# A change to a kernel

A Trainium2 kernel in raw Bass. Each change is traced through the code before it is run; then its result is given, and at the end why.

## The inputs

From the reference program:

~~~python
D_MODEL = 1024
BATCH = 1
SEQ = 1024
DEPTH = 1
ATTN_HEADS = 8
ATTN_KV_GROUPS = 2
HEAD_DIM = 64
IDX_HEADS = 4
IDX_DIM = 64
TOPK_MAX = 256
Q_BLOCK = 128
NUM_BUCKETS = 32
MAX_DISTANCE = 128
HGRN_HEADS = 4
HGRN_DIM = 128
HGRN_CHUNK = 64
CONV_W = 512
CONV_K = 3
D_FF = 4 * D_MODEL
ATTN_W = ATTN_HEADS * HEAD_DIM
KV_W = ATTN_KV_GROUPS * HEAD_DIM
HGRN_W = HGRN_HEADS * HGRN_DIM
N_BRANCH = 3
EPS = 1e-6
SPLITS = (ATTN_W, KV_W, KV_W,
          IDX_HEADS * IDX_DIM, IDX_DIM, IDX_HEADS,
          HGRN_W, HGRN_W, HGRN_W, HGRN_W,
          CONV_W, CONV_W, CONV_W,
          N_BRANCH * D_MODEL)
D_IN_PROJ = sum(SPLITS)
MLA_HEADS = 4
QK_NOPE_DIM = 128
QK_ROPE_DIM = 64
QK_DIM = QK_NOPE_DIM + QK_ROPE_DIM
V_HEAD_DIM = 128
Q_LORA_RANK = 512
KV_LORA_RANK = 256
MLA_WIDTH = MLA_HEADS * V_HEAD_DIM
ROPE_THETA = 10000.0
POOL_WINDOWS = (2, 4, 8, 16)
POOL_GROUPS = len(POOL_WINDOWS)
POOL_WIDTH = D_MODEL - MLA_WIDTH
POOL_GROUP_DIM = POOL_WIDTH // POOL_GROUPS
def setup_inputs(seed=0):
    out = dict(first_inputs(seed))
    for name, value in second_inputs(seed + 1).items():
        if name != "x":
            out[name + "_2"] = value
    return out
def setup_inputs(seed=0):
    import zlib
    import numpy as np
    out = dict(_drawn_inputs(seed))
    spreads = {}
    factors = {'q_norm_g': 8.0,
     'k_norm_g': 8.0,
     'hgrn_norm_g': 8.0,
     'ln_mlp_g': 3.107,
     'q_norm_g_2': 8.0,
     'kv_norm_g_2': 8.0,
     'ln_b_2': 2.87}
    for name, (base, spread) in spreads.items():
        noise = np.random.default_rng([zlib.crc32(name.encode()), seed]).standard_normal(out[name].shape)
        drawn = base * np.exp(spread * noise) if base else spread * noise
        out[name] = __import__('jax').numpy.asarray(drawn.astype(out[name].dtype))
    for name, factor in factors.items():
        out[name] = (out[name] * factor).astype(out[name].dtype)
    return out
~~~

## The kernel

This version passes the check below. Parts that the changes do not touch are left out, as marked.

~~~python
from contextlib import ExitStack
import numpy as np
import concourse.bass as bass
from concourse import mybir
F32 = mybir.dt.float32
F32R = mybir.dt.float32r
I32 = mybir.dt.int32
ACT = mybir.ActivationFunctionType
ALU = mybir.AluOpType
AX = mybir.AxisListType
P = 128
S = 1024
D = 1024
NT = D // P
NB = S // P
# ... lines 16 to 21 left out
HG_HEADS = 4
LEVELS = 7
CONV_T = 4
# ... lines 25 to 33 left out
N_QK, N_CONV, N_HG, N_GATE = 9, 12, 16, 24
# ... lines 35 to 43 left out
FIRST = {}
# ... lines 45 to 58 left out
def shape_constants():
# ... lines 60 to 94 left out
    masks = np.zeros((P, LEVELS + 1, P), np.int32)
    for lv in range(LEVELS):
        m = 64 >> lv
        same = (i[:, None] // (2 * m)) == (i[None, :] // (2 * m))
        masks[:, lv, :] = same & ((i[:, None] // m) % 2 == 0) & ((i[None, :] // m) % 2 == 1)
    masks[:, LEVELS, :] = np.eye(P, dtype=np.int32)
# ... lines 101 to 103 left out
for _name, _w in (("ln_mix", 8), ("ln_mlp", 8), ("hg_norm", 1), ("q_norm", 1), ("k_norm", 1), ("conv", 12),
                  ("pool_scale", 4), ("q_norm_2", 4), ("kv_norm_2", 2), ("ln_g", 8), ("ln_b", 8)):
    SMALL[_name] = (_c, _w)
    _c += _w
N_SMALL = _c
def attention_uses(st, heads):
    uses, n = [("qk", st, 0)], NB * heads
    for i in range(n + 3):
        uses += [("qk", st, i + 1)] * (i + 1 < n)
# ... lines 113 to 123 stand in the diff
def misc_plan():
    uses = [("stat", "x"), "iwT"]
    uses += [("idx", b, h) for b in range(2, NB) for h in range(IDX_HEADS)]
    uses += ["vT"] + [("bias", h) for h in range(HEADS)]
    uses += [key for key in GATE_PHASE if key[0] != "G"]
    uses += attention_uses(0, HEADS)
    uses += ["ss1"]
    uses += [("pool", g) for g in range(4)]
    uses += [("stat", "xq"), ("stat", "xkv"), ("swap", 0), ("swap", 1), ("swap", 2)]
    uses += [("v2T", h) for h in range(MLA_HEADS)]
    uses += attention_uses(1, MLA_HEADS)
    uses += ["mu", ("stat", "var")]
    plan, ready, free = {}, [0, 0], [0, 0]
    for m, key in enumerate(uses):
        s = m % 2
        ready[s] += not (isinstance(key, tuple) and key[0] == "stat")
# ... lines 140 to 142 left out
STATS = [("x", NT)] + [(("qk", j), 1) for j in range(5)] + [(("hg", h), 1) for h in range(HG_HEADS)]
STATS += [("xq", 4), ("xkv", 2), ("var", NT)]
STAT_BASE, STAT_NO = {}, {}
_c = 0
for _i, (_k, _w) in enumerate(STATS):
    STAT_BASE[_k], STAT_NO[_k] = _c, _i
    _c += _w
def build(nc, t):
    with ExitStack() as ctx:
        BASE = 16512
        MISC = misc_plan()
        def sem(name):
            return ctx.enter_context(nc.semaphore(name))
        def at(name, kb, shape, dt=F32):
            return nc.alloc_sbuf_tensor_at(name, shape, dt, offset=BASE + int(kb * 1024))
# ... lines 158 to 165 left out
        V1 = at("V1", 152, [P, NB, P])
# ... lines 167 to 171 left out
        iw = at("iw", 195, [P, NB, IDX_HEADS])
# ... lines 173 to 175 left out
        hmask = at("hmask", 195.5, [P, LEVELS + 1, P], I32)
        rstd = at("rstd", 199.5, [P, S])
        assert 184 * 1024 + N_CST * 4 <= 194.5 * 1024 and N_SMALL * 4 <= 512
        hq = at("hq", 88, [P, 4, S])
        hG = at("hG", 104, [P, S])
        hk = at("hk", 108, [P, S])
        hE = at("hE", 112, [P, 2, S])
        hW = at("hW", 120, [P, 2, S])
        hattn = at("hattn", 128, [P, NB, P])
        hiT = at("hiT", 132, [P, NB, P])
        hkT = at("hkT", 136, [P, NB, P])
# ... lines 187 to 192 stand in the diff
        ysp = at("ysp", 24, [P, 12, 2, S], F32R)
        gates = at("gates", 120, [P, 2, 3, S])
        prod = at("prod", 144, [P, 2, S])
        mixed = at("mixed", 152, [P, NT, S])
        xB = at("xB", 88, [P, NT, S])
        tmpn = at("tmpn", 158, [P, 2, S])
# ... lines 199 to 227 left out
        proj = nc.dram_tensor("proj", (N_CONV + N_HG + N_GATE, P, S), F32, kind="Internal").ap()
        ydram = nc.dram_tensor("ydram", (8, P, S), F32, kind="Internal").ap()
        att_dram = nc.dram_tensor("att_dram", (P, 5 * S), F32, kind="Internal").ap()
        pen_dram = nc.dram_tensor("pen_dram", (P, 4608), F32, kind="Internal").ap()
        skew = nc.dram_tensor("skew", (HEADS, P, 384), F32, kind="Internal")
# ... lines 233 to 241 left out
        spilled = [sem(f"spilled{i}") for i in range(4)]
        squares = sem("squares")
        squares_used = sem("squares_used")
        rstd_ok = sem("rstd_ok")
# ... lines 246 to 257 left out
        toep_in = sem("toep_in")
        parked = sem("parked")
        att_in = sem("att_in")
        pen_in = sem("pen_in")
        gate_ok = sem("gate_ok")
        ss_sq = sem("ss_sq")
# ... lines 264 to 271 stand in the diff
        hk_ok = sem("hk_ok")
        expo = sem("expo")
        decay = sem("decay")
        weighted = sem("weighted")
        hfin = sem("hfin")
        l_ok = sem("l_ok")
# ... lines 278 to 301 left out
        def SM(name, j=0):
            a = SMALL[name][0]
            return small[:, a + j:a + j + 1]
        EPSV = C("rope")[:, 1:2]
        LNEPSV = C("rope")[:, 2:3]
        def mpair(key):
            return pair[2 + MISC[key][0]]
        def wait_ready(eng, key):
            s, r, _ = MISC[key]
            eng.wait_ge(ready[s], r)
        def wait_done(eng, key):
            s, _, f = MISC[key]
            eng.wait_ge(free[s], f + 1)
# ... lines 315 to 320 left out
        def F(key):
            return free[MISC[key][0]]
# ... lines 323 to 334 left out
        def _(sp):
            def load_units(name, first, count, kt):
                src = t[name]
                def body(n, par, hn, rel):
                    if isinstance(n, int) and n < 2:
                        pass
                    else:
                        sp.wait_ge(w_split, n - 1)
                    row = src[rel, :, :] if isinstance(rel, int) else \
                        src[bass.ds(rel, 1), :, :].rearrange("a p n -> p (a n)")
                    sp.dma_start(raw[:, par, 0:kt * P], row).then_inc(w_in[par], 16)
                units(sp, first, count, 2, body)
            sp.dma_start(cst[:, :], t["cst"]).then_inc(consts_in, 16)
            sp.dma_start(small[:, :], t["small"]).then_inc(consts_in, 16)
            sp.dma_start(rb[:, :], t["rel_bias"]).then_inc(consts_in, 16)
            sp.dma_start(hmask[:, :, :].rearrange("p a b -> p (a b)"), t["masks"]).then_inc(consts_in, 16)
            for j in range(NT):
                sp.dma_start(X0[:, j, :], t["xT"][j * P:(j + 1) * P, :]).then_inc(x_in[0], 16)
# ... lines 353 to 359 stand in the diff
                src = bass.AP(skew, h * P * 384 + 127, [[383, P], [1, 256]])
                sp.dma_start(toep[:, h, :], src).then_inc(toep_in, 16)
            for k in range(8):
                if k >= 2:
                    sp.wait_ge(lo_ok, NT + 4 + k - 1)
                sp.dma_start(sq[:, k % 2, :], ydram[k]).then_inc(yin_in[k % 2], 16)
            load_units("w_up", FIRST["up"], N_UP, 4)
            sp.wait_ge(mixed_ok, NT)
            for j in range(NT):
                sp.dma_start(xB[:, j, :], t["xT"][j * P:(j + 1) * P, :]).then_inc(x_in[1], 16)
# ... lines 370 to 375 left out
            for k in range(NT):
                sp.wait_ge(fin_ok, k + 1)
                sp.dma_start(t["outT"][k * P:(k + 1) * P, :], fin[:, k % 2, :]).then_inc(fin_out[k % 2], 16)
            for k in range(2):
                sp.wait_ge(fin_out[k], 16 * (NT // 2))
        @block.gpsimd
        def _(pool):
            def split_units(first, count, kt):
                def body(n, par, hn, rel):
# ... lines 385 to 391 left out
                    nc.gpsimd.tensor_tensor(w_lo[:, par, 0:w], raw[:, par, 0:w],
                                            w_hi[:, par, 0:w].bitcast(F32), ALU.subtract).then_inc(w_split, 1)
# ... lines 394 to 403 left out
        def _(pe):
# ... lines 405 to 434 left out
            def stat(key, name, srcs_n):
                base = STAT_BASE[key]
                wait_room(pe, stat_key(key))
                for k in range(srcs_n):
                    c = base + k
                    pe.wait_ge(squares, c + 1)
# ... lines 441 to 476 left out
            transposes("vT", lambda c: att[:, 8, c * P:(c + 1) * P], NB)
            for h in range(HEADS):
                key = ("bias", h)
                wait_room(pe, key)
                nc.tensor.matmul(mpair(key)[:, 0:384], rb[:, h:h + 1].broadcast_to([BUCKETS, P]),
                                 C("bucket", BUCKETS), start=True, stop=True).then_inc(R(key), 1)
            products(N_QK, N_CONV + N_HG, 8, hA, lA, 4)
            n = N_IN - N_GATE
            for key in GATE_PHASE:
                h = key[1] if len(key) > 1 else None
                if key[0] == "G":
                    product(n, n % 2, n // 2, 8, hA, lA)
                    n += 1
                elif key[:2] == ("stat", "qk"):
                    stat(("qk", key[2]), "mean64", 1)
# ... lines 492 to 498 stand in the diff
                    if lv < LEVELS:
                        pe.wait_ge(weighted, h * (LEVELS + 1) + lv + 1)
                        ks, qs = hW[:, lv % 2, :], hW[:, lv % 2, :]
                    else:
                        pe.wait_ge(hk_ok, h + 1)
                        ks, qs = hk[:, :], hq[:, 0, :]
                    wait_room(pe, key)
                    for c in range(NB):
                        cc = slice(c * P, (c + 1) * P)
                        mm = nc.tensor.matmul(mpair(key)[:, cc], ks[:, cc], qs[:, cc], start=True, stop=True)
                    mm.then_inc(R(key), 1)
                elif key[0] == "kT":
                    pe.wait_ge(weighted, (h + 1) * (LEVELS + 1))
                    transposes(key, lambda c: hW[:, 1, c * P:(c + 1) * P], NB)
                elif key[0] == "dS":
                    wait_done(pe, ("kT", h))
                    wait_done(pe, ("iT", h))
                    wait_room(pe, key)
                    for c in range(NB - 1):
                        mm = nc.tensor.matmul(mpair(key)[:, c * P:(c + 1) * P], hkT[:, c, :], hiT[:, c, :],
                                              start=True, stop=True)
                    mm.then_inc(R(key), 1)
                elif key[0] == "o":
                    wait_done(pe, ("dS", h))
                    wait_done(pe, ("lv", h, LEVELS))
                    wait_done(pe, ("lv", h, LEVELS - 1))
                    pe.wait_ge(hfin, h + 1)
# ... lines 526 to 533 left out
            def attention(st, heads, dv, buf, logits, values, i0, b0):
                N = NB * heads
                def qk(i):
                    key = ("qk", st, i)
                    wait_room(pe, key)
                    logits(i // heads, i % heads, mpair(key)).then_inc(R(key), 1)
# ... lines 540 to 645 left out
            for r in range(3):
                key = ("swap", r)
                src = qr[:, r, :] if r < 2 else kr[:, :]
# ... lines 649 to 681 left out
        def _(act):
            steps = [0]
            def step(ins):
                steps[0] += 1
                ins.then_inc(act_step, 1)
                act.wait_ge(act_step, steps[0])
            def stat(key, srcs, room, eps=EPSV, src_ok=None):
                base = STAT_BASE[key]
                mk = stat_key(key)
                for k, src in enumerate(srcs):
# ... lines 692 to 696 left out
                    nc.scalar.activation(sq[:, c % 2, :], src, ACT.Square).then_inc(squares, 1)
                act.wait_ge(squares_used, base + len(srcs))
                root(mk, room, eps)
            def root(mk, room, eps):
                if room:
                    act.wait_ge(*room)
                nc.scalar.activation(rstd[:, :], mpair(mk)[:, :], ACT.Ln, bias=eps).then_inc(F(mk), 1)
                wait_done(act, mk)
                nc.scalar.activation(rstd[:, :], rstd[:, :], ACT.Exp, scale=-0.5).then_inc(rstd_ok, 1)
# ... lines 706 to 714 left out
            def read_unit(n, par, hn, dst, func):
                act.wait_ge(unit_mm, n + 1)
                nc.scalar.activation(dst, pair[par][:, :], func).then_inc(unit_out[par], 1)
            for n in range(N_QK):
# ... lines 719 to 724 left out
                if n == 2:
                    c = 0
                    for b in range(2, NB):
                        for h in range(IDX_HEADS):
# ... lines 729 to 732 left out
                            nc.scalar.activation(sq[:, c % 2, 0:w], mpair(("idx", b, h))[:, 0:w], ACT.Relu) \
                              .then_inc(F(("idx", b, h)), 1)
                            c += 1
            wait_ready(act, "vT")
            nc.scalar.copy(V1[:, :, :].rearrange("p a b -> p (a b)"), mpair("vT")[:, :]).then_inc(F("vT"), 1)
            act.wait_ge(idx_used, 6 * IDX_HEADS)
            for h in range(HEADS):
# ... lines 740 to 743 left out
                nc.scalar.mul(sq[:, h % 2, 0:384], mpair(key)[:, 0:384], float(HD) ** 0.5).then_inc(F(key), 1)
                wait_done(act, key)
                act.dma_start(skew.ap()[h], sq[:, h % 2, 0:384]).then_inc(skew_out, 16)
            def spill(first, quads, funcs, peel):
                def quad(i, q):
                    for s in range(4):
                        n = first + s
                        a = i * 4 + n
                        rel = i * 4 + (n - N_QK)
                        if q != 0:
                            act.wait_ge(spilled[s], (i + (first - N_QK) // 4) * 16)
# ... lines 755 to 757 left out
                        dst = proj[rel, :, :] if isinstance(rel, int) else \
                            proj[bass.ds(rel, 1), :, :].rearrange("a p n -> p (a n)")
                        act.dma_start(dst, stage[:, s, :]).then_inc(spilled[s], 16)
                if peel:
                    quad(0, 0)
                with act.Fori(int(peel), quads) as i:
                    quad(i, None)
# ... lines 765 to 781 stand in the diff
                if key[0] == "G":
                    s = (n - N_QK) % 4
                    act.wait_ge(spilled[s], 16 * ((n - N_QK) // 4))
                    read_unit(n, n % 2, n // 2, stage[:, s, :], ACT.Copy)
                    act.wait_ge(unit_out[n % 2], n // 2 + 1)
                    act.dma_start(proj[n - N_QK], stage[:, s, :]).then_inc(spilled[s], 16)
                    n += 1
                    gates_read += 1
                    if gates_read == 2:
                        act.wait_ge(rstd_used, 5)
                        act.dma_start(att_dram, att[:, 3:8, :].rearrange("p a b -> p (a b)")) \
                           .then_inc(parked, 16)
                        act.dma_start(pen_dram, pen[:, :]).then_inc(parked, 16)
                        for s in range(4):
# ... lines 796 to 806 stand in the diff
                elif key[0] == "stat":
                    h = key[2]
# ... lines 809 to 831 stand in the diff
                elif key[0] == "kT":
# ... lines 833 to 838 stand in the diff
                N = NB * heads
                for i in range(N + 1):
                    if i < N:
                        w = n_keys(st, i // heads)
                        act.wait_ge(nm_ok, i0 + i + 1)
                        if i >= 2:
                            act.wait_ge(pT_ps, i0 + i - 1)
                        nc.scalar.activation(buf["Pm"][:, i % 2, 0:w], buf["L"][:, i % 2, 0:w], ACT.Exp,
                                             bias=tiny[:, 12 + i % 4:13 + i % 4],
# ... lines 848 to 855 left out
            for b in (NB - 2, NB - 1):
# ... lines 857 to 897 left out
            def high_x(n, par, hn, rel):
                act.wait_ge(unit_out[par], hn + 1)
                dst, src = tile(actA, rel, 0), tile(xB, rel)
                nc.scalar.copy(dst, src).then_inc(hi_ok, 1)
# ... lines 902 to 930 left out
            for h in range(MLA_HEADS):
# ... lines 932 to 935 left out
                nc.scalar.copy(V2[:, :, h * P:(h + 1) * P],
                               mpair(key)[:, :].rearrange("p (a b) -> p a b", b=P)).then_inc(F(key), 1)
# ... lines 938 to 944 left out
        def _(dve):
            steps = [0]
            def step(ins):
                steps[0] += 1
                ins.then_inc(dve_step, 1)
                dve.wait_ge(dve_step, steps[0])
            V = nc.vector
            def low(c, dst, src, hi):
                dve.wait_ge(hi_ok, c + 1)
                V.tensor_tensor(dst, src, hi.bitcast(F32), ALU.subtract).then_inc(lo_ok, 1)
            def norm_split(c0, q0, tiles, gains, tmp, dst):
                for k in range(len(tiles) + 1):
                    if k < len(tiles):
                        if k >= 2:
                            dve.wait_ge(lo_ok, c0 + k - 1)
                        V.scalar_tensor_tensor(tmp[:, k % 2, :], tiles[k], gains[k], rstd[:, :],
                                               ALU.mult, ALU.mult).then_inc(nrm, 1)
# ... lines 962 to 966 left out
            dve.wait_ge(rstd_ok, 1)
            norm_split(0, 0, [X0[:, j, :] for j in range(NT)], [SM("ln_mix", j) for j in range(NT)], tmpn, actA)
            wait_ready(dve, "iwT")
            V.tensor_scalar(iw[:, :, :], mpair("iwT")[:, :].rearrange("p (a b) -> p a b", b=P)[:, :, 64:68],
                            float(IDX_HEADS) ** -0.5 * float(HD) ** -0.5, None, ALU.mult).then_inc(F("iwT"), 1)
# ... lines 972 to 974 left out
            for b in range(2, NB):
                w = P * (b + 1)
                sc = pen[:, off(b):off(b) + w]
                for h in range(IDX_HEADS):
                    wait_done(dve, ("idx", b, h))
                    src = sq[:, c % 2, 0:w]
                    if h == 0:
                        V.tensor_scalar(sc, src, iw[:, b, h:h + 1], None, ALU.mult).then_inc(idx_used, 1)
# ... lines 983 to 988 left out
                step(V.tensor_tensor(sc[:, w - P:w], sc[:, w - P:w], C("causal"), ALU.add))
# ... lines 990 to 993 left out
            for b in range(2, NB):
# ... lines 995 to 1002 left out
                V.tensor_scalar(sc, sc, 2 * FILL, NEG, ALU.is_gt, ALU.mult).then_inc(pen_ok, 1)
            for j in range(5):
                dve.wait_ge(rstd_ok, 2 + j)
                g = SM("q_norm") if j < 4 else SM("k_norm")
                if j == 0:
                    dve.wait_ge(unit_out[0], 5)
                V.scalar_tensor_tensor(att[:, 3 + j, :], att[:, 3 + j, :], g, rstd[:, :],
# ... lines 1010 to 1051 stand in the diff
                                            ALU.min, ALU.subtract))
                dve.wait_ge(hk_raw, h + 1)
# ... lines 1054 to 1064 stand in the diff
                    V.tensor_tensor(wv[:, :, 1, :], v(hq[:, 0, :])[:, :, 1, :], ev[:, :, 1, :], ALU.mult)
                    V.tensor_tensor(wv[:, :, 0, :], v(hk[:, :])[:, :, 0, :], ev[:, :, 0, :],
                                    ALU.mult).then_inc(weighted, 1)
# ... lines 1068 to 1083 stand in the diff
                for c in range(1, NB - 1):
                    ins = V.scalar_tensor_tensor(hS[:, c + 1, :], hS[:, c, :], tiny[:, c:c + 1],
                                                 dS[:, c * P:(c + 1) * P], ALU.mult, ALU.add)
                    if c < NB - 2:
# ... lines 1088 to 1101 stand in the diff
                    if i < N:
                        b, h = i // heads, i % heads
                        w, key = n_keys(st, b), ("qk", st, i)
                        m = mask(b, h)
                        wait_ready(dve, key)
                        if i >= 2:
                            dve.wait_ge(p_ok, i0 + i - 1)
                        V.tensor_tensor_reduce(buf["L"][:, i % 2, 0:w], mpair(key)[:, 0:w], m, scale, -3.0e38,
                                               ALU.add, ALU.max, tiny[:, 8 + i % 4:9 + i % 4]) \
                         .then_inc(F(key), 1)
                        wait_done(dve, key)
                        V.tensor_scalar(tiny[:, 12 + i % 4:13 + i % 4], tiny[:, 8 + i % 4:9 + i % 4], -1.0,
                                        None, ALU.mult).then_inc(nm_ok, 1)
                    if 2 <= i < N + 2:
# ... lines 1116 to 1118 left out
                        step(V.reciprocal(tiny[:, 20 + j % 4:21 + j % 4], tiny[:, 16 + j % 4:17 + j % 4]))
# ... lines 1120 to 1123 left out
                        V.tensor_scalar(buf["O"][:, b % 2, h * dv:(h + 1) * dv], pair[1][:, a:a + dv],
                                        tiny[:, 20 + j % 4:21 + j % 4], None, ALU.mult).then_inc(o_ok, 1)
                    if i >= 4 and (i - 3) % heads == 0:
                        b = (i - 3) // heads - 1
                        key = ("yT", st, b)
                        wait_ready(dve, key)
# ... lines 1130 to 1135 stand in the diff
            for b in (NB - 2, NB - 1):
                wait_done(dve, ("yT", 0, b))
            for k in range(12):
                low(NT + k, ysp[:, k, 1, :], yT[:, k, :] if k < 4 else sq[:, k % 2, :], ysp[:, k, 0, :])
            first = FIRST["up"]
            with dve.Fori(0, 4) as i:
                for jj in range(2):
                    mx = mixed[:, bass.ds(i * 2 + jj, 1), :].rearrange("p a n -> p (a n)")
                    for br in range(3):
                        n = first + 3 * jj + br
# ... lines 1146 to 1149 left out
                        dst = mx if br == 0 else prod[:, br - 1, :]
                        V.tensor_tensor(dst, pair[par][:, :], gates[:, jj, br, :], ALU.mult) \
                         .then_inc(unit_out[par], 1)
                        dve.wait_ge(unit_out[par], hn + 1)
                        if br == 1:
                            V.tensor_tensor(mx, mx, prod[:, 0, :], ALU.add).then_inc(mix_step, 1)
                        if br == 2:
                            dve.wait_ge(mix_step, i * 2 + (jj + 1))
                            V.tensor_tensor(mx, mx, prod[:, 1, :], ALU.add).then_inc(mixed_ok, 1)
# ... lines 1159 to 1163 left out
            def add_x(n, par, hn, rel):
                dve.wait_ge(unit_mm, n + 1)
                x = tile(xB, rel)
                V.tensor_tensor(x, pair[par][:, :], x, ALU.add).then_inc(unit_out[par], 1)
            V.memset(prod[:, 1, :], 0.0).then_inc(ss_sum, 1)
            def add_x_square(n, par, hn, rel):
# ... lines 1170 to 1172 left out
                V.tensor_tensor(prod[:, 0, :], x, x, ALU.mult).then_inc(ss_sq, 1)
                dve.wait_ge(ss_sq, rel + 1)
                dve.wait_ge(ss_sum, rel + 1)
                V.tensor_tensor(prod[:, 1, :], prod[:, 1, :], prod[:, 0, :], ALU.add).then_inc(ss_sum, 1)
# ... lines 1177 to 1180 left out
            dve.wait_ge(rstd_ok, 11)
# ... lines 1182 to 1185 left out
            for g in range(N_GROUP):
# ... lines 1187 to 1189 left out
                def split_u(n, par, hn, rel):
                    c = n - (FIRST["mlp"] + 8 * g)
                    dve.wait_ge(relu_ok, c + 1)
                    V.tensor_copy(tile(uB, rel, 0), mt[:, par, :]).then_inc(hfin, 1)
                    dve.wait_ge(hfin, c + (HG_HEADS + 1))
                    V.tensor_tensor(tile(uB, rel, 1), mt[:, par, :], tile(uB, rel, 0).bitcast(F32),
                                    ALU.subtract).then_inc(u_ok, 1)
# ... lines 1197 to 1199 left out
                else:
                    def add_split(n, par, hn, rel):
# ... lines 1202 to 1204 left out
                        V.tensor_tensor(tile(actA, rel, 1), tile(xB, rel), tile(actA, rel, 0).bitcast(F32),
                                        ALU.subtract).then_inc(lo_ok, 1)
                    units(dve, n0 + 8, 8, 2, add_split)
            base += NT
            for g, win in enumerate(POOL_WINDOWS):
# ... lines 1210 to 1213 left out
                src = u2[:, g, :]
                for d in range(g + 1):
                    sh = 1 << d
                    dst = sq[:, d % 2, :]
                    step(V.tensor_copy(dst[:, 0:sh], src[:, 0:sh]))
                    step(V.tensor_tensor(dst[:, sh:S], src[:, sh:S], src[:, 0:S - sh], ALU.add))
                    src = dst
# ... lines 1221 to 1225 left out
                V.tensor_tensor(u2[:, g, 0:16], other, u2[:, g, 0:16], ALU.subtract).then_inc(pooled_ok, 1)
            for g in range(4):
# ... lines 1228 to 1231 left out
                V.scalar_tensor_tensor(gb[:, g, :], mpair(key)[:, :], SM("pool_scale", g), gb[:, g, :],
                                       ALU.mult, ALU.mult).then_inc(F(key), 1)
            dve.wait_ge(rstd_ok, 12)
# ... lines 1235 to 1238 left out
            dve.wait_ge(rstd_ok, 13)
# ... lines 1240 to 1260 left out
            for r in range(3):
# ... lines 1262 to 1264 left out
                V.tensor_tensor(rtmp[:, :], mpair(key)[:, :], cs[:, 1, :], ALU.mult).then_inc(F(key), 1)
                wait_done(dve, key)
                step(V.tensor_tensor(x, x, cs[:, 0, :], ALU.mult))
                V.tensor_tensor(x, x, rtmp[:, :], ALU.add).then_inc(roped, 1)
                dve.wait_ge(roped, r + 1)
            made = [0]
            def mask2(b, h):
                if h == 0:
                    made[0] += 1
                    V.tensor_scalar(pen2[:, b % 2, :], posb[:, :], posqf[:, b:b + 1], NEG,
                                    ALU.is_gt, ALU.mult).then_inc(pen2_ok, 1)
# ... lines 1276 to 1284 left out
            for j in range(NT):
                src = u2[:, j, :] if j < 4 else gb[:, j - 4, :]
                low(base + j, actA[:, 1, j, :], src, actA[:, 0, j, :])
            def add_scaled(n, par, hn, rel):
# ... lines 1289 to 1295 left out
                else:
                    dve.wait_ge(mu_sum, rel)
                    V.tensor_tensor(mu[:, :], mu[:, :], x, ALU.add).then_inc(mu_sum, 1)
# ... lines 1299 to 1304 left out
            V.tensor_copy(mu[:, :], mpair("mu")[:, :]).then_inc(F("mu"), 1)
            wait_done(dve, "mu")
            for j in range(NT):
                ins = V.tensor_tensor(xB[:, j, :], xB[:, j, :], mu[:, :], ALU.subtract)
                ins.then_inc(centred, 1)
            dve.wait_ge(centred, NT)
            dve.wait_ge(rstd_ok, 14)
            for j in range(NT):
# ... lines 1313 to 1316 left out
                V.tensor_scalar(fin[:, j % 2, :], xB[:, j, :], SM("ln_b", j), None, ALU.add).then_inc(fin_ok, 1)
# ... lines 1318 to 1333 left out
def kernel(**inputs):
# ... lines 1335 to 1339 left out
    aq, ak, av, iq, ik, iw, hq, hf, hi, hg, cb, cc, ch, gt = (w[:, cut[i]:cut[i + 1]] for i in range(14))
# ... lines 1341 to 1386 left out
~~~

## The check

Each version is built for the chip and then run in the instruction-level simulator with its race detector on. The run must end, and the outputs must be finite and agree with the reference within bounds. A version can fail by a data race, a semaphore race, a deadlock, NaN or inf, wrong values, a read of memory that it has not written, or a refusal by the build. The simulator fills memory that was never written with NaN and refuses most reads of bytes that still belong to an earlier tile. The race detector takes semaphore waits and drains, with what follows from them, as order. Queue order serves between TensorE's matmuls and transposes, except in the row-tile case below; on another engine it does not order a compute instruction's write after an earlier compute instruction's read, whatever the distance. It also counts as data races, when nothing orders them, two engines on one PSUM bank and 32-partition quadrant, reads included; two matmuls from different row tiles of one tiling mode into one bank and quadrant; and two Pool instructions in which different Q7 cores both read or both write the same 16 partitions, the cores being counted from each operand's start partition. A wait on an engine's compute instruction covers its earlier compute instructions. Most reads of SBUF or PSUM bytes last written under another tensor's name are refused, padding included.

## Change 1, to the kernel above

~~~diff
--- before.py
+++ after.py
@@ -113,11 +113,12 @@
         uses += [("yT", st, (i - 2) // heads - 1)] * (i >= 3 and (i - 2) % heads == 0)
     return uses
 def gate_phase():
-    order = [("G",)] + [("stat", "qk", j) for j in range(5)] + [("G",)] * 7
+    order = [("G",)] + [("stat", "qk", j) for j in range(5)] + [("G",)] * 6 + [("iT", 0)]
     for h in range(HG_HEADS):
-        order += [("iT", h), ("lv", h, 0), ("lv", h, 1), ("G",), ("lv", h, 2), ("lv", h, 3), ("G",)]
+        order += [("lv", h, 0), ("lv", h, 1), ("G",), ("lv", h, 2), ("lv", h, 3), ("G",)]
         order += [("lv", h, 4), ("lv", h, 5), ("G",), ("lv", h, 6), ("lv", h, 7), ("kT", h), ("G",)]
-        order += [("dS", h), ("o", h), ("stat", "hg", h)]
+        order += [("dS", h), ("o", h)] + [("iT", h + 1)] * (h + 1 < HG_HEADS) + [("stat", "hg", h)]
+    order += [("G",)]
     assert order.count(("G",)) == N_GATE
     return order
 GATE_PHASE = gate_phase()
@@ -187,6 +188,9 @@
         hS = at("hS", 140, [P, NB, P])
         hqG = at("hqG", 144, [P, S])
         hy = at("hy", 148, [P, S])
+        cin = at("cin", 88, [P, 3 * CONV_T, S])
+        cu = at("cu", 136, [P, S])
+        cy = at("cy", 140, [P, 2, S])
         at1 = dict(L=at("a_L", 24, [P, 2, S]), Pm=at("a_P", 32, [P, 2, S]), PT=at("a_PT", 40, [P, 2, S]),
                    O=at("a_O", 48, [P, 2, HALF]))
         yT = at("yT", 158, [P, 4, S])
@@ -264,8 +268,11 @@
         ss_sum = sem("ss_sum")
         mu_sum = sem("mu_sum")
         mix_step = sem("mix_step")
-        head_in = sem("head_in")
-        y_out = sem("y_out")
+        conv_in = [sem(f"conv_in{i}") for i in range(CONV_T)]
+        zi_in = sem("zi_in")
+        q_in = sem("q_in")
+        g_in = sem("g_in")
+        y_out = [sem("y_out0"), sem("y_out1")]
         y_made = sem("y_made")
         lsg = sem("lsg")
         hk_raw = sem("hk_raw")
@@ -353,7 +360,8 @@
             load_units("w_in", 0, N_IN, 8)
             sp.wait_ge(skew_out, 16 * HEADS)
             sp.wait_ge(y_made, CONV_T + HG_HEADS)
-            sp.wait_ge(y_out, 16 * (CONV_T + HG_HEADS))
+            for par in range(2):
+                sp.wait_ge(y_out[par], 16 * ((CONV_T + HG_HEADS) // 2))
             sp.dma_start(att[:, 3:8, :].rearrange("p a b -> p (a b)"), att_dram).then_inc(att_in, 16)
             sp.dma_start(pen[:, :], pen_dram).then_inc(pen_in, 16)
             for h in range(HEADS):
@@ -492,7 +500,7 @@
                 elif key[0] == "stat":
                     stat(("hg", key[2]), "mean128", 1)
                 elif key[0] == "iT":
-                    pe.wait_ge(head_in, 16 * (CONV_T + h + 1))
+                    pe.wait_ge(zi_in, 16 * (h + 1))
                     transposes(key, lambda c: hq[:, 2, c * P:(c + 1) * P], NB)
                 elif key[0] == "lv":
                     lv = key[2]
@@ -765,17 +773,26 @@
             spill(N_QK, N_CONV // 4, [ACT.Copy] * 4, True)
             spill(N_QK + N_CONV, N_HG // 4, [ACT.Copy] * 3 + [ACT.Silu], False)
             act.wait_ge(skew_out, 16 * HEADS)
-            def load_tiles(j):
-                if j < CONV_T:
-                    src, dst = proj[3 * j:3 * j + 3], hq[:, 0:3, :]
-                else:
-                    a = N_CONV + 4 * (j - CONV_T)
-                    src, dst = proj[a:a + 4], hq[:, :, :]
-                act.dma_start(dst, src.rearrange("a p n -> p a n")).then_inc(head_in, 16)
+            def load_head(h, first, count, landed):
+                a = N_CONV + 4 * h + first
+                act.dma_start(hq[:, first:first + count, :], proj[a:a + count].rearrange("a p n -> p a n")) \
+                   .then_inc(landed, 16)
             def store_y(j):
                 act.wait_ge(y_made, j + 1)
-                k = 4 + j if j < CONV_T else j - CONV_T
-                act.dma_start(ydram[k], hy[:, :]).then_inc(y_out, 16)
+                if j < CONV_T:
+                    act.dma_start(ydram[4 + j], cy[:, j % 2, :]).then_inc(y_out[j % 2], 16)
+                else:
+                    act.dma_start(ydram[j - CONV_T], hy[:, :]).then_inc(y_out[j % 2], 16)
+            def before_levels(h):
+                act.wait_ge(zi_in, 16 * (h + 1))
+                step(nc.scalar.activation(hE[:, 1, :], hq[:, 1, :], ACT.Abs))
+                step(nc.scalar.activation(hE[:, 1, :], hE[:, 1, :], ACT.Exp, scale=-1.0))
+                nc.scalar.activation(hE[:, 1, :], hE[:, 1, :], ACT.Ln, bias=1.0).then_inc(lsg, 1)
+                act.wait_ge(hk_raw, h + 1)
+                nc.scalar.activation(hk[:, :], hk[:, :], ACT.Exp, scale=-1.0).then_inc(hk_ok, 1)
+                for lv in range(2):
+                    act.wait_ge(expo, h * (LEVELS + 1) + lv + 1)
+                    nc.scalar.activation(hE[:, lv % 2, :], hE[:, lv % 2, :], ACT.Exp).then_inc(decay, 1)
             n, quads, gates_read = N_IN - N_GATE, (N_CONV + N_HG) // 4, 0
             for key in GATE_PHASE:
                 h = key[1] if len(key) > 1 else None
@@ -796,11 +813,18 @@
                             act.wait_ge(spilled[s], 16 * quads)
                     if gates_read == 3:
                         act.wait_ge(parked, 32)
-                        load_tiles(0)
-                    if 4 <= gates_read <= 8:
-                        store_y(gates_read - 4) if gates_read < 8 else None
-                        if gates_read < 8:
-                            load_tiles(gates_read - 3)
+                        for j in range(CONV_T):
+                            act.dma_start(cin[:, 3 * j:3 * j + 3, :],
+                                          proj[3 * j:3 * j + 3].rearrange("a p n -> p a n")).then_inc(conv_in[j], 16)
+                    if gates_read in (4, 5, 6):
+                        store_y(gates_read - 4)
+                    if gates_read == 5:
+                        load_head(0, 1, 2, zi_in)
+                        load_head(0, 0, 1, q_in)
+                        load_head(0, 3, 1, g_in)
+                    if gates_read == 7:
+                        store_y(CONV_T - 1)
+                        before_levels(0)
                 elif key[:2] == ("stat", "qk"):
                     j = key[2]
                     stat(("qk", j), [att[:, 3 + j, :]], (rstd_used, j) if j else None)
@@ -809,23 +833,26 @@
                     stat(("hg", h), [mpair(("o", h))[:, :]], (rstd_used, 5) if h == 0 else (y_made, CONV_T + h))
                     store_y(CONV_T + h)
                     if h < HG_HEADS - 1:
-                        load_tiles(CONV_T + h + 1)
+                        load_head(h + 1, 3, 1, g_in)
                 elif key[0] == "iT":
-                    act.wait_ge(head_in, 16 * (CONV_T + h + 1))
-                    step(nc.scalar.activation(hE[:, 1, :], hq[:, 1, :], ACT.Abs))
-                    step(nc.scalar.activation(hE[:, 1, :], hE[:, 1, :], ACT.Exp, scale=-1.0))
-                    nc.scalar.activation(hE[:, 1, :], hE[:, 1, :], ACT.Ln, bias=1.0).then_inc(lsg, 1)
                     wait_ready(act, key)
+                    if h:
+                        wait_ready(act, ("o", h - 1))
                     nc.scalar.copy(hiT[:, :, :].rearrange("p a b -> p (a b)"), mpair(key)[:, :]) \
                       .then_inc(F(key), 1)
-                    act.wait_ge(hk_raw, h + 1)
-                    nc.scalar.activation(hk[:, :], hk[:, :], ACT.Exp, scale=-1.0).then_inc(hk_ok, 1)
                 elif key[0] == "lv":
                     lv = key[2]
-                    if lv < LEVELS:
+                    if lv == 2 and h < HG_HEADS - 1:
+                        act.wait_ge(expo, h * (LEVELS + 1) + 1)
+                        wait_ready(act, ("iT", h))
+                        load_head(h + 1, 1, 2, zi_in)
+                    if 2 <= lv < LEVELS:
                         act.wait_ge(expo, h * (LEVELS + 1) + lv + 1)
                         nc.scalar.activation(hE[:, lv % 2, :], hE[:, lv % 2, :], ACT.Exp).then_inc(decay, 1)
-                    else:
+                    elif lv == LEVELS:
+                        if h == 0:
+                            for par in range(2):
+                                act.wait_ge(y_out[par], 16 * (CONV_T // 2))
                         nc.scalar.activation(hqG[:, :], hG[:, :], ACT.Exp).then_inc(decay, 1)
                         act.wait_ge(expo, (h + 1) * (LEVELS + 1))
                         nc.scalar.activation(hE[:, 1, :], hE[:, 1, :], ACT.Exp).then_inc(decay, 1)
@@ -833,6 +860,11 @@
                     wait_ready(act, key)
                     nc.scalar.copy(hkT[:, :, :].rearrange("p a b -> p (a b)"), mpair(key)[:, :]) \
                       .then_inc(F(key), 1)
+                    if h < HG_HEADS - 1:
+                        act.wait_ge(hfin, h + 1)
+                        wait_ready(act, ("lv", h, LEVELS))
+                        load_head(h + 1, 0, 1, q_in)
+                        before_levels(h + 1)
                 elif key[0] == "o":
                     wait_ready(act, key)
             def attention(st, heads, buf, i0):
@@ -1010,42 +1042,43 @@
                                        ALU.mult, ALU.mult).then_inc(rstd_used, 1)
             dve.wait_ge(pen_ok, 9)
             dve.wait_ge(parked, 32)
+            for j in range(CONV_T):
+                dve.wait_ge(conv_in[j], 16)
+                y = cy[:, j % 2, :]
+                step(V.tensor_tensor(cu[:, :], cin[:, 3 * j, :], cin[:, 3 * j + 1, :], ALU.mult))
+                if j >= 2:
+                    dve.wait_ge(y_out[j % 2], 16 * (j // 2))
+                step(V.tensor_scalar(y, cu[:, :], SM("conv", 2 * 4 + j), None, ALU.mult))
+                for d in (1, 2):
+                    step(V.scalar_tensor_tensor(y[:, d:S], cu[:, 0:S - d], SM("conv", (2 - d) * 4 + j),
+                                                y[:, d:S], ALU.mult, ALU.add))
+                V.tensor_tensor(y, y, cin[:, 3 * j + 2, :], ALU.mult).then_inc(y_made, 1)
+                dve.wait_ge(y_made, j + 1)
             step(V.memset(hattn[:, :, :], 0.0))
-            for j in range(CONV_T):
-                dve.wait_ge(head_in, 16 * (j + 1))
-                step(V.tensor_tensor(hG[:, :], hq[:, 0, :], hq[:, 1, :], ALU.mult))
-                step(V.tensor_scalar(hk[:, :], hG[:, :], SM("conv", 2 * 4 + j), None, ALU.mult))
-                for d in (1, 2):
-                    step(V.scalar_tensor_tensor(hk[:, d:S], hG[:, 0:S - d], SM("conv", (2 - d) * 4 + j),
-                                                hk[:, d:S], ALU.mult, ALU.add))
-                if j:
-                    dve.wait_ge(y_out, 16 * j)
-                V.tensor_tensor(hy[:, :], hk[:, :], hq[:, 2, :], ALU.mult).then_inc(y_made, 1)
-            for h in range(HG_HEADS):
-                e0 = h * (LEVELS + 1)
-                def exponents(lv):
-                    dst = hE[:, lv % 2, :]
-                    if lv < LEVELS:
-                        m = 64 >> lv
-                        gv = hG[:, :].rearrange("p (n x m) -> p n x m", x=2, m=m)
-                        dv = dst.rearrange("p (n x m) -> p n x m", x=2, m=m)
-                        mid = gv[:, :, 0, m - 1:m].broadcast_to([P, S // (2 * m), m])
-                        V.tensor_tensor(dv[:, :, 1, :], gv[:, :, 1, :], mid, ALU.subtract)
-                        V.tensor_tensor(dv[:, :, 0, :], mid, gv[:, :, 0, :], ALU.subtract).then_inc(expo, 1)
-                    else:
-                        gv = hG[:, :].rearrange("p (n m) -> p n m", m=P)
-                        V.tensor_tensor(dst.rearrange("p (n m) -> p n m", m=P),
-                                        gv[:, :, P - 1:P].broadcast_to([P, NB, P]), gv,
-                                        ALU.subtract).then_inc(expo, 1)
-                def keep(lv):
-                    key = ("lv", h, lv)
-                    wait_ready(dve, key)
-                    if lv:
-                        wait_done(dve, ("lv", h, lv - 1))
-                    V.copy_predicated(hattn[:, :, :],
-                                      hmask[:, lv:lv + 1, :].broadcast_to([P, NB, P]),
-                                      mpair(key)[:, :].rearrange("p (a b) -> p a b", b=P)).then_inc(F(key), 1)
+            def exponents(lv):
+                dst = hE[:, lv % 2, :]
+                if lv < LEVELS:
+                    m = 64 >> lv
+                    gv = hG[:, :].rearrange("p (n x m) -> p n x m", x=2, m=m)
+                    dv = dst.rearrange("p (n x m) -> p n x m", x=2, m=m)
+                    mid = gv[:, :, 0, m - 1:m].broadcast_to([P, S // (2 * m), m])
+                    V.tensor_tensor(dv[:, :, 1, :], gv[:, :, 1, :], mid, ALU.subtract)
+                    V.tensor_tensor(dv[:, :, 0, :], mid, gv[:, :, 0, :], ALU.subtract).then_inc(expo, 1)
+                else:
+                    gv = hG[:, :].rearrange("p (n m) -> p n m", m=P)
+                    V.tensor_tensor(dst.rearrange("p (n m) -> p n m", m=P),
+                                    gv[:, :, P - 1:P].broadcast_to([P, NB, P]), gv,
+                                    ALU.subtract).then_inc(expo, 1)
+            def keep(h, lv):
+                key = ("lv", h, lv)
+                wait_ready(dve, key)
+                if lv:
+                    wait_done(dve, ("lv", h, lv - 1))
+                V.copy_predicated(hattn[:, :, :], hmask[:, lv:lv + 1, :].broadcast_to([P, NB, P]),
+                                  mpair(key)[:, :].rearrange("p (a b) -> p a b", b=P)).then_inc(F(key), 1)
+            def before_levels(h):
                 dve.wait_ge(lsg, h + 1)
+                dve.wait_ge(zi_in, 16 * (h + 1))
                 V.scalar_tensor_tensor(hk[:, :], hq[:, 1, :], 0.0, hE[:, 1, :], ALU.max, ALU.add) \
                  .then_inc(hk_raw, 1)
                 step(V.scalar_tensor_tensor(hE[:, 0, :], hq[:, 1, :], 0.0, hE[:, 1, :],
@@ -1054,11 +1087,30 @@
                 step(V.tensor_tensor_scan(hG[:, :], C("reset"), hE[:, 0, :], 0.0, ALU.mult, ALU.add))
                 exponents(0)
                 exponents(1)
+            def finish(h):
+                key = ("o", h)
+                wait_ready(dve, key)
+                dve.wait_ge(squares, STAT_BASE[("hg", h)] + 1)
+                if h:
+                    j = CONV_T + h - 1
+                    dve.wait_ge(y_out[j % 2], 16 * (j // 2 + 1))
+                dve.wait_ge(g_in, 16 * (h + 1))
+                V.scalar_tensor_tensor(hy[:, :], mpair(key)[:, :], SM("hg_norm"), hq[:, 3, :],
+                                       ALU.mult, ALU.mult).then_inc(F(key), 1)
+                wait_done(dve, key)
+                dve.wait_ge(rstd_ok, 7 + h)
+                V.tensor_tensor(hy[:, :], hy[:, :], rstd[:, :], ALU.mult).then_inc(y_made, 1)
+            before_levels(0)
+            for h in range(HG_HEADS):
+                e0 = h * (LEVELS + 1)
                 dve.wait_ge(hk_ok, h + 1)
+                dve.wait_ge(q_in, 16 * (h + 1))
                 for lv in range(LEVELS):
                     dve.wait_ge(decay, h * (LEVELS + 2) + lv + 1)
                     if lv >= 2:
                         wait_ready(dve, ("lv", h, lv - 2))
+                    elif h:
+                        wait_ready(dve, ("lv", h - 1, LEVELS - 1) if lv == 0 else ("kT", h - 1))
                     m = 64 >> lv
                     v = lambda a: a.rearrange("p (n x m) -> p n x m", x=2, m=m)
                     wv, ev = v(hW[:, lv % 2, :]), v(hE[:, lv % 2, :])
@@ -1068,16 +1120,21 @@
                     if lv + 2 <= LEVELS:
                         dve.wait_ge(weighted, e0 + lv + 1)
                         exponents(lv + 2)
+                    if lv == 1 and h:
+                        finish(h - 1)
                     if lv >= 1:
-                        keep(lv - 1)
+                        keep(h, lv - 1)
                 dve.wait_ge(decay, h * (LEVELS + 2) + LEVELS + 1)
                 step(V.tensor_copy(tiny[:, 0:8], hqG[:, P - 1:S:P]))
                 V.tensor_tensor(hqG[:, :], hqG[:, :], hq[:, 0, :], ALU.mult).then_inc(hfin, 1)
                 dve.wait_ge(decay, (h + 1) * (LEVELS + 2))
                 wait_ready(dve, ("lv", h, LEVELS - 2))
                 V.tensor_tensor(hW[:, 1, :], hk[:, :], hE[:, 1, :], ALU.mult).then_inc(weighted, 1)
-                keep(LEVELS - 1)
-                keep(LEVELS)
+                keep(h, LEVELS - 1)
+                keep(h, LEVELS)
+                if h + 1 < HG_HEADS:
+                    dve.wait_ge(weighted, e0 + LEVELS + 1)
+                    before_levels(h + 1)
                 wait_ready(dve, ("dS", h))
                 dS = mpair(("dS", h))
                 step(V.tensor_copy(hS[:, 1, :], dS[:, 0:P]))
@@ -1088,14 +1145,7 @@
                         step(ins)
                     else:
                         ins.then_inc(F(("dS", h)), 1)
-                wait_ready(dve, ("o", h))
-                dve.wait_ge(squares, STAT_BASE[("hg", h)] + 1)
-                dve.wait_ge(y_out, 16 * (CONV_T + h))
-                V.scalar_tensor_tensor(hy[:, :], mpair(("o", h))[:, :], SM("hg_norm"), hq[:, 3, :],
-                                       ALU.mult, ALU.mult).then_inc(F(("o", h)), 1)
-                wait_done(dve, ("o", h))
-                dve.wait_ge(rstd_ok, 7 + h)
-                V.tensor_tensor(hy[:, :], hy[:, :], rstd[:, :], ALU.mult).then_inc(y_made, 1)
+            finish(HG_HEADS - 1)
             def attention(st, heads, dv, scale, buf, i0, b0, mask, write):
                 N = NB * heads
                 for i in range(N + 4):
@@ -1130,6 +1180,8 @@
                         src = mpair(key)[:, 0:HALF].rearrange("p (a b) -> p a b", b=P)
                         write(b, src).then_inc(F(key), 1)
             dve.wait_ge(pen_in, 16)
+            for s in range(4):
+                dve.wait_ge(spilled[s], 16 * (N_CONV + N_HG + N_GATE) // 4)
             attention(0, HEADS, HD, float(HD) ** -0.5, at1, 0, 0,
                       lambda b, h: pen[:, off(b):off(b) + P * (b + 1)],
                       lambda b, src: V.tensor_copy(yT[:, :, b * P:(b + 1) * P], src))
~~~

### Trace

1. Hunks in order.
- `gate_phase`: one fewer G before the heads, `iT` of head h+1 moved between `o` and `stat` of head h, and one G at the end.
- Buffers: `cin` 88–136, `cu` 136–140, `cy` 140–148.
- Semaphores: `conv_in[4]`, `zi_in`, `q_in`, `g_in`, `y_out[2]` replace `head_in` and `y_out`.
- SP: waits on both `y_out`.
- PE: `iT` waits on `zi_in`.
- ACT: `load_head`, `store_y`, `before_levels`; loads at gates 3 and 5, `lv` 2, `kT`, `stat`.
- DVE: convolution in `cin/cu/cy`, `before_levels`, `finish` delayed by a head, new waits on `hW` reuse, `spilled` wait before attention.

2. Counts. G: 1+6+16+1 = 24, so the assert holds. `16 * (N_CONV + N_HG + N_GATE) // 4` is 832 // 4 = 208, an integer, and 52 units over four slots give 13 stores each, 208. `y_out[par]`: four stores each, 64 = 16*(8//2). Seven more semaphores than before is small growth.

3. Does `cin` land on live bytes? It is issued after `act.wait_ge(parked, 32)`, which follows `rstd_used` 5. That DVE count covers the earlier `pen` writes. The `att` and `pen` reads by DMA are complete. PE's reads for `vT` and `idx` precede results ACT has already consumed. The exact offsets of `att` and `pen` are left out.

4. Convolution. j=0 waits `conv_in[0]` 16, makes `cu` and `cy[0]`, each through `step` but for the last multiply. Is `cu` rewritten too early at j=1? `dve.wait_ge(y_made, j + 1)` covers the reads. j=2 waits `y_out[0]` 16 (store 0) and j=3 waits `y_out[1]` 16. Store 2 is issued only after `y_made` 3 and store 3 only after `y_made` 4, so no other increment can meet these. ACT issues stores 0, 1, 2, 3 at gates 4, 5, 6, 7; each needs only stores already issued. No cycle.

5. Head 0 loads at gate 5 write `hq`, which is `cin` tiles 0..3. Tile 3 belongs to j=1. `store_y(1)` has just waited `y_made` 2, so both readers are done. `hE[:,1]` at 116 is `cin` tile 7, written by ACT after `store_y(3)` waited `y_made` 4. The `hattn` memset at 128 and `hk` at 108 follow DVE's own wait for 4. `hiT` at 132 comes later on ACT.

6. `cy` against `hS` and `hqG`. ACT waits both `y_out` at 32 before the first `hqG` exp. `hS[:,1]` is written by DVE after `decay` LEVELS+1, which that exp increments, so the stores precede it transitively. `hkT` over `cu` follows far later.

7. Reloads for head h+1. `hq[1:3]` at lv 2: DVE's reads of `hq[1]` precede `expo` h*8+1, PE's read of `hq[2]` precedes `iT` ready, and ACT's Abs is stepped. `hq[0]` at `kT`: `hfin` h+1 covers the DVE reads and `wait_ready(act, ("lv", h, LEVELS))` covers PE. `hq[3]` follows `y_made`, thus after `finish(h)`. New contents are awaited by `zi_in`, `q_in`, `g_in`; PE's lv 7 gets `q_in` through `weighted`. Each counter has one load in flight.

8. `before_levels(h+1)` against head h. ACT rewrites `hE[1]` after `kT` ready, and PE's `kT` waited `weighted` (h+1)*8, the last DVE read. DVE rewrites `hk`, `hE[0]` and `hG` after `weighted` e0+8 and `keep(h, LEVELS)`, which awaited PE's lv 7 read of `hk`. ACT's `hG` read is behind `decay`. ACT Abs, Exp, Ln give `lsg`; DVE gives `hk_raw`, then `expo` twice; ACT gives `decay` twice. DVE's total per head is 8 `expo`, 8 `weighted`; ACT's is 9 `decay`, matching LEVELS+2. None of these waits needs `dS`, so DVE reaches `dS` afterwards.

9. PSUM slots. Relative indices: iT0=0, lv 1..8, kT=9, dS=10, o=11, iT1=12, stat0=13. Stat0 now shares `o0`'s slot. Can PE block there for ever? Stat's `wait_room` needs `finish(0)` to free `o0`. DVE reaches it at head 1, lv 1, after two weightings whose `decay` came from ACT at `kT`, and whose `wait_ready` keys are lv 6 and `kT` of head 0. `finish(0)` also needs `squares`, which ACT makes after the `iT1` copy. `iT1` needs only the dS slot, freed by DVE in head 0. So `o0` is freed, PE runs the stat, ACT makes `rstd_ok` 7, DVE goes on. Middle heads repeat this; head 3 has no `iT`, and `finish(3)` closes it. ACT's Square and DVE's read of `o` are ordered by `squares`.

10. PE's readers. `hiT` is overwritten after `wait_ready(act, ("o", h - 1))`. `hattn` is first touched in head h+1 by `keep(h+1, 0)`, after `finish(h)` awaited `o`. `hW[0]` and `hW[1]` are guarded by lv 6 and `kT`. `hqG`, `hS` and `tiny` rewrites come after `o` or after DVE's completed chain. `hy` for h=1 waits `y_out[0]` 48, h=2 `y_out[1]` 48, h=3 `y_out[0]` 64; all are exact. `rstd` reuse is held by `y_made` 4+h.

11. The final G. It reads activations on PE and then spills. DVE's first `at1` write waits for `("qk",0,0)`, issued by PE after that product, so the product is complete. Do attention's transposes overwrite `pair` before ACT reads unit 60? They consume `Pm`, which ACT produces after that read, so the data dependency would cover it; the PE wait lines are left out. `stage` against attention's outputs is closed by `spilled` 208. DVE waiting there is harmless, since ACT's last store needs nothing that DVE does after that wait.

12. SP's reload of `att`, `pen`, `toep` waits `y_made` 8, which no longer implies that the last product has finished. If `toep` lay over `hA`/`lA`, DMA would race with PE. The offsets of `toep`, `att` and `actA` are left out, so no finding can rest on this.

13. Read names: `hq`, `hE`, `hk`, `hG`, `hW`, `hattn`, `hiT`, `hkT`, `hS[1:]`, `hqG` and `hy` are all written under their own names after `cin`, `cu`, `cy`. New operands are fp32 SBUF on DVE or ACT and plain HWDGE copies, which are legal. No data race, cycle or value change is visible. The riskiest new access is the load of `hq[0]` at `kT`, closed by `hfin` h+1 and lv 7 ready; the residual doubt is step 12. The forecast is a pass.

Verdict before the run: it passes the check (chance of passing: 75 in 100).

### Result

The version passed the check.

## Why change 1 passed

A near version failed with a semaphore race:

~~~text
SemaphoreRace: DVE (I-10740) waits for semaphore $149 y_out >= 16, which can be met by Activation (I-8512) (incremented it to 16) and also by Activation (I-8519) (incremented it to 32): on hardware the wait may pass after either.
~~~

From that version to this one (the hunks that bear on the fault; 3 others are left out):

~~~diff
--- before.py
+++ after.py
@@ -273,5 +273,5 @@
         q_in = sem("q_in")
         g_in = sem("g_in")
-        y_out = sem("y_out")
+        y_out = [sem("y_out0"), sem("y_out1")]
         y_made = sem("y_made")
         lsg = sem("lsg")
@@ -780,7 +781,7 @@
                 act.wait_ge(y_made, j + 1)
                 if j < CONV_T:
-                    act.dma_start(ydram[4 + j], cy[:, j % 2, :]).then_inc(y_out, 16)
+                    act.dma_start(ydram[4 + j], cy[:, j % 2, :]).then_inc(y_out[j % 2], 16)
                 else:
-                    act.dma_start(ydram[j - CONV_T], hy[:, :]).then_inc(y_out, 16)
+                    act.dma_start(ydram[j - CONV_T], hy[:, :]).then_inc(y_out[j % 2], 16)
             def before_levels(h):
                 act.wait_ge(zi_in, 16 * (h + 1))
@@ -850,4 +851,7 @@
                         nc.scalar.activation(hE[:, lv % 2, :], hE[:, lv % 2, :], ACT.Exp).then_inc(decay, 1)
                     elif lv == LEVELS:
+                        if h == 0:
+                            for par in range(2):
+                                act.wait_ge(y_out[par], 16 * (CONV_T // 2))
                         nc.scalar.activation(hqG[:, :], hG[:, :], ACT.Exp).then_inc(decay, 1)
                         act.wait_ge(expo, (h + 1) * (LEVELS + 1))
@@ -1044,5 +1048,5 @@
                 step(V.tensor_tensor(cu[:, :], cin[:, 3 * j, :], cin[:, 3 * j + 1, :], ALU.mult))
                 if j >= 2:
-                    dve.wait_ge(y_out, 16 * (j - 1))
+                    dve.wait_ge(y_out[j % 2], 16 * (j // 2))
                 step(V.tensor_scalar(y, cu[:, :], SM("conv", 2 * 4 + j), None, ALU.mult))
                 for d in (1, 2):
~~~

The easiest break is reuse of `cy[:, 0, :]` at j = 2. Stores 0 and 1 can then be in flight together, since ACT issues store 1 without waiting for store 0 to land. In the near version both incremented one `y_out`, and DVE waited `16 * (j - 1)` = 16. The message says that wait can be met by two Activation instructions, one taking the count to 16 and the other to 32; the counts 16 and 32 are the first two increments of `y_out`, so they are stores 0 and 1.

Here `.then_inc(y_out[j % 2], 16)` and `dve.wait_ge(y_out[j % 2], 16 * (j // 2))` split the counts. At j = 2 only store 0 can have raised `y_out[0]`. Store 2 needs `y_made` 3, which DVE gives after the wait. At j = 3, `y_out[1]` works the same way with stores 1 and 3. The deciding rule is in the message, and the Trainium skill's DMA page gives the chip's reason: two DMAs in flight on one semaphore can mix their engine completions, so a wait that counts only the first can pass before it has landed; the page advises one semaphore per in-flight slot.

The later `hS` and `hqG` bytes overlap `cy`. ACT's waits for both counts at 32, before head 0's `hqG` exponential, cover all four stores.

The trace in hindsight. The forecast was right. Step 4 decided it: it showed that each parity wait can be met by one store only, and step 6 closed the `cy` overlap. One claim in step 9 is false: "`iT1` needs only the dS slot". PE also executes `pe.wait_ge(zi_in, 16 * (h + 1))`, which is 32 for head 1. That load is issued at `lv` 2 of head 0, so no cycle follows. These counts recompute: 208, 9 `decay` per head, and 48, 48, 64 for `hy`. Steps 3, 11 and 12 touch left-out offsets or waits. The pass settles, for the checker only, the `toep` and `att` reload doubt of step 12.

To carry over. When a change lets two DMA stores be in flight from alternating buffers, check, for every wait on their completion semaphore, that each increment it does not count is ordered after the wait or after the increments it counts. A semaphore per buffer holds if the next store on it cannot be issued until the waiting engine has passed that wait.
